# A change to a kernel

A Trainium2 kernel in Tile for eight cores. Each change is traced through the code before it is run; then its result is given, and at the end why.

## The inputs

From the reference program:

~~~python
D_MODEL = 2048
BATCH = 1
SEQ = 256
DEPTH = 2
N_MIXERS = 2
BLOCK = 128
NEG_INF = -1e30
RMS_EPS = 1e-6
FOX_HEAD_DIM = 64
FOX_HEADS = D_MODEL // FOX_HEAD_DIM
FOX_WIDTH = FOX_HEADS * FOX_HEAD_DIM
FOX_IN = 4 * FOX_WIDTH + FOX_HEADS
SWA_HEAD_DIM = 64
SWA_Q_HEADS = D_MODEL // SWA_HEAD_DIM
SWA_KV_HEADS = SWA_Q_HEADS // 8
SWA_GROUP = SWA_Q_HEADS // SWA_KV_HEADS
SWA_WINDOW = 128
SWA_WIDTH = SWA_Q_HEADS * SWA_HEAD_DIM
SWA_KV_WIDTH = SWA_KV_HEADS * SWA_HEAD_DIM
SWA_IN = 2 * SWA_WIDTH + 2 * SWA_KV_WIDTH
ROPE_THETA = 500000.0
ROT_DIM = SWA_HEAD_DIM // 4
N_FOX_LAYERS = (DEPTH + 1) // 2
N_SWA_LAYERS = DEPTH // 2
kernel_name = "fox_swa_sink_interleaved_gated_hybrid"
_drawn_inputs = setup_float32
def setup_float32(seed: int = 0) -> dict:
    key = jax.random.key(0)
    ks = jax.random.split(key, 10)
    x = jax.random.normal(ks[0], (BATCH, SEQ, D_MODEL), jnp.float32)
    norm_g = 1.0 + 0.02 * jax.random.normal(ks[1], (DEPTH, D_MODEL), jnp.float32)
    fox_w_in = jax.random.normal(ks[2], (N_FOX_LAYERS, D_MODEL, FOX_IN), jnp.float32) * D_MODEL ** -0.5
    fox_b_f = (jnp.linspace(1.0, 6.0, FOX_HEADS, dtype=jnp.float32)[None, :]
               + 0.1 * jax.random.normal(ks[3], (N_FOX_LAYERS, FOX_HEADS), jnp.float32))
    fox_w_out = jax.random.normal(ks[4], (N_FOX_LAYERS, FOX_WIDTH, D_MODEL), jnp.float32) * FOX_WIDTH ** -0.5
    swa_w_in = jax.random.normal(ks[5], (N_SWA_LAYERS, D_MODEL, SWA_IN), jnp.float32) * D_MODEL ** -0.5
    swa_sinks = 0.5 * jax.random.normal(ks[6], (N_SWA_LAYERS, SWA_Q_HEADS), jnp.float32)
    swa_w_out = jax.random.normal(ks[7], (N_SWA_LAYERS, SWA_WIDTH, D_MODEL), jnp.float32) * SWA_WIDTH ** -0.5
    final_g = 1.0 + 0.02 * jax.random.normal(ks[8], (D_MODEL,), jnp.float32)
    return {"x": x, "norm_g": norm_g, "fox_w_in": fox_w_in, "fox_b_f": fox_b_f,
            "fox_w_out": fox_w_out, "swa_w_in": swa_w_in, "swa_sinks": swa_sinks,
            "swa_w_out": swa_w_out, "final_g": final_g}
def setup_float32(seed=0):
    import zlib
    import numpy as np
    out = dict(_drawn_inputs(seed))
    spreads = {}
    factors = {'norm_g': 6.62, 'swa_sinks': 60.662, 'final_g': 8.166}
    for name, (base, spread) in spreads.items():
        noise = np.random.default_rng([zlib.crc32(name.encode()), seed]).standard_normal(out[name].shape)
        drawn = base * np.exp(spread * noise) if base else spread * noise
        out[name] = __import__('jax').numpy.asarray(drawn.astype(out[name].dtype))
    for name, factor in factors.items():
        out[name] = (out[name] * factor).astype(out[name].dtype)
    return out
def setup_inputs():
    return {k: jnp.asarray(v).astype(jnp.bfloat16) for k, v in setup_float32(0).items()}
~~~

## The kernel

This version passes the check below.

~~~python
import numpy as np
from concourse import mybir, bass
import concourse.tile as tile
BF = mybir.dt.bfloat16
F16 = mybir.dt.float16
F32 = mybir.dt.float32
AF = mybir.ActivationFunctionType
ALU = mybir.AluOpType
AX = mybir.AxisListType
NEG = -1e30
EPS = 1e-6
CS = 16.0
ALL8 = ("core_a", "core_b", "hbm")
def input_shard_spec():
    return {
        "fox_w_out": (None, None, ALL8),
        "swa_w_out": (None, None, ALL8),
        "final_g": (ALL8,),
        "x": (None, None, ALL8),
        "norm_g": (None, ALL8),
        "fox_b_f": (None, ALL8),
        "swa_sinks": (None, ALL8),
    }
def _consts():
    p = np.arange(128)
    inv = 500000.0 ** (-np.arange(8, dtype=np.float32) / 8)
    cos = np.zeros((128, 2, 16), np.float32)
    sin = np.zeros((128, 2, 16), np.float32)
    for b in range(2):
        ang = (p + 128 * b).astype(np.float32)[:, None] * inv[None, :].astype(np.float32)
        cos[:, b] = np.concatenate([np.cos(ang), np.cos(ang)], 1)
        sin[:, b] = np.concatenate([-np.sin(ang), np.sin(ang)], 1)
    cf = np.concatenate([cos.reshape(128, 32), sin.reshape(128, 32)], 1).astype(np.float32)
    unit = np.concatenate([np.ones((128, 32)), np.zeros((128, 32))], 1)
    return cf, np.concatenate([cf, unit], 0).astype(np.float32)
def kernel(tc, ins, outs):
    nc = tc.nc
    x_d = ins["x"][0]
    wi1, wi2 = ins["fox_w_in"][0], ins["swa_w_in"][0]
    wo1_d, wo2_d = ins["fox_w_out"][0], ins["swa_w_out"][0]
    out_d = outs[0][0]
    pid = nc.partition_id()
    cf_np, cu_np = _consts()
    cf_d = nc.inline_tensor(cf_np, name="cf_tab")
    cu_d = nc.inline_tensor(cu_np, name="cu_tab")
    DVE, ACT, POOL, PE = nc.vector, nc.scalar, nc.gpsimd, nc.tensor
    SYNC = mybir.DependencyInfo(mybir.DependencyClass.Sync, mybir.DependencyReason.DATA)
    from contextlib import ExitStack
    with ExitStack() as es:
        P = es.enter_context(tc.sbuf_pool(name="sb", bufs=1))
        PS = es.enter_context(tc.psum_pool(name="ps", bufs=8))
        def sb(shape, dt, name):
            return P.tile(shape, dt, name=name)
        def ps(shape, dt, name):
            return PS.tile(shape, dt, name=name, tag="bank")
        SY, SC = nc.sync, nc.scalar
        es.enter_context(tc.manual_schedule(engines=None))
        x_o = sb([128, 2, 256], BF, "x_o")
        ident = sb([128, 128], BF, "ident")
        gc = sb([128, 4], BF, "gc")
        wfo = sb([128, 2, 32], BF, "wfo")
        bf_b = sb([128, 4], BF, "bf_b")
        cf, cu = sb([128, 64], F32, "cf"), sb([128, 64], F32, "cu")
        sk_b = sb([128, 4], BF, "sk_b")
        gf_b = sb([128, 256], BF, "gf_b")
        SY.dma_start(out=x_o[:], in_=x_d.rearrange("(b p) c -> p b c", p=128))
        SC.dma_start(out=gc[:, 0:2], in_=ins["norm_g"][0].rearrange("(m p) -> p m", p=128))
        SC.dma_start(out=bf_b[:], in_=ins["fox_b_f"][0].partition_broadcast(128))
        ACT.preload_act_table_set("natural_log_exp_and_others")
        wqk = sb([128, 2, 8, 2, 256], BF, "wqk")
        wv = sb([128, 2, 8, 256], BF, "wv")
        wg = sb([128, 2, 8, 256], BF, "wg")
        wo1 = sb([128, 2, 8, 256], BF, "wo1")
        w2 = sb([128, 2, 8, 320], BF, "w2")
        w2g = sb([128, 2, 8, 256], BF, "w2g")
        wo2 = sb([128, 2, 8, 256], BF, "wo2")
        def rows(w):
            return w.rearrange("(r m p) c -> p m r c", p=128, m=2)
        wq_v = rows(wi1[:, bass.ds(pid * 256, 256)])
        wk_v = rows(wi1[:, bass.ds(pid * 256 + 2048, 256)])
        wv_v = rows(wi1[:, bass.ds(pid * 256 + 4096, 256)])
        wg_v = rows(wi1[:, bass.ds(pid * 256 + 6144, 256)])
        kvh = pid // 2
        q2_v = rows(wi2[:, bass.ds(pid * 256, 256)])
        odd = pid % 2
        u2_v = rows(wi2[:, bass.ds(kvh * 64 + odd * 256 + 2048, 64)])
        g2_v = rows(wi2[:, bass.ds(pid * 256 + 2560, 256)])
        wo1_v, wo2_v = rows(wo1_d), rows(wo2_d)
        quarters = [(m, slice(4 * j, 4 * j + 4)) for m in range(2) for j in range(2)]
        queue = []
        def load(out, in_, behind=None):
            d = SY.dma_start(out=out, in_=in_)
            queue.append(d)
            if behind is None and len(queue) > 4:
                behind = queue[-5]
            if behind is not None:
                tc.add_manual_dep(d.ins, behind.ins.name, SYNC)
        m, s = quarters[0]
        load(wqk[:, m, s, 0, :], wq_v[:, m, s, :])
        SY.dma_start(out=wfo[:], in_=wi1[bass.ds(pid * 256, 256), 8192:8224].rearrange("(m p) c -> p m c", p=128))
        load(wqk[:, m, 0:2, 1, :], wk_v[:, m, 0:2, :])
        wz = sb([128, 256], BF, "wz")
        DVE.memset(wz[:], 0.0)
        mask_c, mask_w, tri_b = (sb([128, 128], BF, n) for n in ("mask_c", "mask_w", "tri_b"))
        cosA, sinA = sb([128, 2, 5, 16], F32, "cosA"), sb([128, 2, 5, 16], F32, "sinA")
        mask2 = mask_c[:].unsqueeze(1).to_broadcast([128, 2, 128])
        mc4 = sb([128, 4, 129], BF, "mc4")
        mw4 = sb([128, 4, 128], BF, "mw4")
        kP = sb([128, 4, 256], F16, "kP")
        vP = sb([128, 2, 4, 128], F16, "vP")
        qP = sb([128, 4, 256], F16, "qP")
        CT = sb([128, 2, 128], F16, "CT")
        sum_row = [(1 - h % 2) * 64 + (h // 2) * 32 for h in range(4)]
        k2P = sb([128, 2, 256], F16, "k2P")
        v2P = [sb([128, 4, 64], F16, f"v2P{b}") for b in range(2)]
        mhalf = sb([128, 2], F32, "mhalf")
        ones_b = sb([128, 1], BF, "ones_b")
        ones_w = sb([128, 128], BF, "ones_w")
        ones_s = sb([128, 128], BF, "ones_s")
        ch = sb([128, 128], F16, "ch")
        cmul = sb([128, 2], F32, "cmul")
        cadd = sb([128, 2], F32, "cadd")
        DVE.memset(ones_s[:], 1.0 / CS)
        DVE.memset(kP[:], 0.0)
        DVE.memset(vP[:], 0.0)
        DVE.memset(mhalf[:], -0.5)
        DVE.memset(ones_w[:], 1.0)
        DVE.memset(CT[:], 0.0)
        yall1 = [[sb([128, 8, 128], F16, f"yall1_{b}{m}") for m in range(2)] for b in range(2)]
        xall = [[sb([128, 8, 128], F16, f"xall_{b}{m}") for m in range(2)] for b in range(2)]
        yall2 = [[sb([128, 8, 128], F16, f"yall2_{b}{m}") for m in range(2)] for b in range(2)]
        pall = [sb([128, 8, 1], F32, f"pall_{b}") for b in range(2)]
        fall = [sb([128, 8, 256], BF, f"fall_{b}") for b in range(2)]
        cols2 = [((0, 128), (128, 128)), ((0, 128), (128, 64), (192, 64))]
        sall = [sb([128, 8, len(cols2[b])], F32, f"sall_{b}") for b in range(2)]
        xT = [sb([128, 8, 256], F16, f"xT_{m}") for m in range(2)]
        fxa = sb([128, 8, 10], F32, "fxa")
        uall = [sb([128, 8, 64], F16, f"uall_{b}") for b in range(2)]
        dests = [*uall, *xT, fxa, *yall1[0], *yall1[1], *xall[0], *xall[1], *yall2[0], *yall2[1]]
        cc = es.enter_context(tc.collective(replica_groups=[list(range(8))], shared_outs=[d[:] for d in dests + pall + sall + fall], sems=len(dests) + 5))
        sem_of = {id(d): cc.sems[i] for i, d in enumerate(dests)}
        sem_out = [cc.sems[len(dests):len(dests) + 2], cc.sems[len(dests) + 2:len(dests) + 5]]
        def send(s, ap, src, **pattern):
            return cc.remote_dma_broadcast_einops(ap, src, remote_sem=s, **(pattern or {"repeat": "R p f -> S p R f"}))
        def gather(dst, src, **pattern):
            s = sem_of[id(dst)]
            cc.wait_inc(s, send(s, dst[:], src, **pattern), acquire=[dst[:]])
        def row_diags(r, n, name, pieces):
            dg = sb([128, n, pieces, 128], BF if pieces == 2 else F16, name + "_dg")
            parts = [r]
            if pieces == 2:
                hi, hf, lo = sb([128, n], BF, name + "_hi"), sb([128, n], F32, name + "_hf"), sb([128, n], F32, name + "_lo")
                DVE.tensor_copy(hi[:], r)
                DVE.tensor_tensor(out=lo[:], in0=r, in1=hi[:], op=ALU.subtract)
                DVE.tensor_copy(hf[:], hi[:])
                parts = [hf, lo]
            for b in range(n):
                for i, c in enumerate(parts):
                    DVE.tensor_scalar(out=dg[:, b, i, :], in0=(ident if pieces == 2 else ch)[:], scalar1=c[:, b:b + 1], scalar2=None, op0=ALU.mult)
            return dg
        def row_mm(dst, dg):
            n, pieces = dg.shape[1], dg.shape[2]
            for i in range(pieces):
                PE.matmul(dst[:].rearrange("p (b t) -> p b t", b=n), lhsT=ones_w[:], rhs=dg[:, :, i, :], start=i == 0, stop=i == pieces - 1)
        warm_ps = ps([128, 256], F32, "warm_ps")
        def warm(n):
            for _ in range(n):
                PE.matmul(warm_ps[:], lhsT=wz[:, 0:128], rhs=wz[:], start=True, stop=True)
        def select(out, in_, op, sign, fill):
            POOL.affine_select(out=out[:], in_=in_, compare_op=op, fill=fill, base=0, pattern=[[-sign, 128]], channel_multiplier=sign)
        select(ident, wz[:, 0:128], ALU.not_equal, 1, 1.0)
        select(tri_b, ones_s[:], ALU.is_ge, -1, 0.0)
        select(mask_c, wz[:, 0:128], ALU.is_ge, 1, NEG)
        POOL.memset(ones_b[:], 1.0)
        POOL.memset(cmul[:, 0:1], 1.0 / 2048)
        POOL.memset(cmul[:, 1:2], 64.0 / 2048)
        POOL.memset(cadd[:, 0:1], EPS)
        POOL.memset(cadd[:, 1:2], 64.0 * EPS)
        warm(10)
        gT = sb([128, 4], F32, "gT")
        DVE.tensor_copy(gT[:, 0:2], gc[:, 0:2])
        xTo = sb([128, 2, 256], F16, "xTo")
        for m in range(2):
            pt = ps([128, 256], BF, "xtp")
            for b in range(2):
                PE.transpose(pt[:, b * 128:(b + 1) * 128], x_o[:, b, m * 128:(m + 1) * 128], ident[:])
            x_done = DVE.tensor_scalar(out=xTo[:, m, :], in0=pt[:], scalar1=gT[:, m:m + 1], scalar2=None, op0=ALU.mult)
            if m == 0:
                gather(xT[m], xTo[:, m, :])
                load(wqk[:, 0, 2:4, 1, :], wk_v[:, 0, 2:4, :], x_done)
        warm(5)
        fps = ps([128, 2, 32], F32, "fps")
        for b in range(2):
            for m in range(2):
                PE.matmul(fps[:, b, :], lhsT=xTo[:, m, b * 128:(b + 1) * 128], rhs=wfo[:, m, :], start=m == 0, stop=m == 1)
        fmsg = sb([128, 8, 2, 5], F32, "fmsg")
        ssq = sb([128, 2], F32, "ssq")
        sqj = [sb([128, 256], F32, f"sqj{b}") for b in range(2)]
        for b in range(2):
            sq_done = DVE.scalar_tensor_tensor(out=sqj[b][:], in0=x_o[:, b, :], scalar=1.0, in1=x_o[:, b, :], op0=ALU.mult, op1=ALU.mult, accum_out=ssq[:, b:b + 1])
        DVE.tensor_copy(fmsg[:, :, :, 4], ssq[:].unsqueeze(1).to_broadcast([128, 8, 2]))
        DVE.tensor_copy(fmsg[:, :, :, 0:4], fps[:].rearrange("p b (s h) -> p s b h", s=8))
        gather(fxa, fmsg[:].rearrange("p s b c -> p s (b c)"), rearrange="R P S F -> S P R F")
        POOL.tensor_copy(ch[:], ident[:])
        warm(4)
        qps = ps([128, 2, 256], F32, "qps")
        kps = ps([128, 2, 256], F32, "kps")
        def qk_proj(m, rs, qk):
            dst = (qps, kps)[qk]
            for r in rs:
                for c in range(2):
                    PE.matmul(dst[:, c, :], lhsT=wqk[:, m, r, qk, c * 128:(c + 1) * 128], rhs=xT[m][:, r, :],
                              start=(m == 0 and r == 0 and c == 0), stop=(m == 1 and r == 7 and c == 1))
        fx = sb([128, 2, 5], F32, "fx")
        fx_done = DVE.tensor_reduce(out=fx[:].rearrange("p b c -> p (b c)"), in_=fxa[:].rearrange("p r c -> p c r"), axis=AX.X, op=ALU.add)
        ms = sb([128, 2], F32, "ms")
        rstd = sb([128, 2], F32, "rstd")
        DVE.tensor_scalar(out=ms[:], in0=fx[:, :, 4], scalar1=1.0 / 2048, scalar2=EPS, op0=ALU.mult, op1=ALU.add)
        POOL.tensor_tensor(out=rstd[:], in0=ms[:], in1=mhalf[:], op=ALU.pow)
        z = sb([128, 2, 4], F32, "z")
        for b in range(2):
            z_done = DVE.scalar_tensor_tensor(out=z[:, b, :], in0=fx[:, b, 0:4], scalar=rstd[:, b:b + 1], in1=bf_b[:], op0=ALU.mult, op1=ALU.add)
        az = sb([128, 2, 4], F32, "az")
        nz = sb([128, 2, 4], F32, "nz")
        POOL.tensor_scalar(out=nz[:], in0=z[:], scalar1=-1.0, scalar2=None, op0=ALU.mult)
        gather(xT[1], xTo[:, 1, :])
        DVE.tensor_tensor(out=az[:], in0=z[:], in1=nz[:], op=ALU.min)
        POOL.memset(qP[:], 0.0)
        for h, r0 in enumerate(sum_row):
            POOL.memset(qP[r0:r0 + 3, h, :], -CS)
        select(mask_w, wz[:, 0:128], ALU.is_gt, -1, NEG)
        m, s = quarters[1]
        load(wqk[:, m, s, 0, :], wq_v[:, m, s, :], sq_done)
        load(wqk[:, m, s, 1, :], wk_v[:, m, s, :])
        for m, s in quarters[:2]:
            load(wv[:, m, s, :], wv_v[:, m, s, :])
        for i, w_v in enumerate((wq_v, wk_v)):
            for m, s in quarters[2:]:
                load(wqk[:, m, s, i, :], w_v[:, m, s, :], (sq_done if i == 0 else None) if s.start == 0 else (z_done if i == 0 else None))
        SY.dma_start(out=gc[:, 2:4], in_=ins["norm_g"][1].rearrange("(m p) -> p m", p=128))
        SY.dma_start(out=sk_b[:], in_=ins["swa_sinks"][0].partition_broadcast(128))
        for w_t, view, qs in ((wv, wv_v, quarters[2:]), (wg, wg_v, quarters), (wo1, wo1_v, quarters)):
            for m, s in qs:
                load(w_t[:, m, s, :], view[:, m, s, :])
        w2_parts = [lambda m, behind=None, j=j: load(w2[:, m, 4 * j:4 * j + 4, 0:256], q2_v[:, m, 4 * j:4 * j + 4, :], behind) for j in range(2)]
        w2_parts.append(lambda m, behind=None: load(w2[:, m, :, 256:320], u2_v[:, m, :, :], behind))
        for part in w2_parts:
            part(0)
        SY.dma_start(out=cf[:], in_=cf_d[:, :])
        SY.dma_start(out=cu[:], in_=cu_d[bass.ds(odd * 128, 128), :])
        xg_done = []
        ez = sb([128, 2, 4], F32, "ez")
        ACT.activation(out=ez[:], in_=az[:], func=AF.Exp)
        lz = sb([128, 2, 4], F32, "lz")
        ACT.activation(out=lz[:], in_=ez[:], func=AF.Ln, bias=1.0)
        ACT.preload_act_table_set("exp_and_others")
        dg1 = row_diags(rstd[:], 2, "r1", 2)
        LF = sb([128, 2, 3, 4], BF, "LF")
        lf, lr = sb([128, 2, 4], F32, "lf"), sb([128, 2, 4], F32, "lr")
        DVE.scalar_tensor_tensor(out=lf[:], in0=z[:], scalar=0.0, in1=lz[:], op0=ALU.min, op1=ALU.subtract)
        DVE.tensor_copy(LF[:, :, 0, :], lf[:])
        DVE.tensor_tensor(out=lr[:], in0=lf[:], in1=LF[:, :, 0, :], op=ALU.subtract)
        DVE.tensor_copy(LF[:, :, 1, :], lr[:])
        DVE.tensor_tensor(out=LF[:, :, 2, :], in0=lr[:], in1=LF[:, :, 1, :], op=ALU.subtract)
        lfb = [LF[:, b].rearrange("p i h -> p (i h)") for b in range(2)]
        cps = ps([128, 2, 12], F32, "cps")
        rps = ps([128, 256], F32, "rps")
        rbc = sb([128, 256], F32, "rbc")
        cs, rem = sb([128, 2, 4], F32, "cs"), sb([128, 2, 4], F32, "rem")
        def sums():
            PE.matmul(cps[:, 0, :], lhsT=tri_b[:], rhs=lfb[0], start=True, stop=False)
            PE.matmul(cps[:, 1, :], lhsT=ones_s[:], rhs=lfb[0], start=False, stop=False)
            PE.matmul(cps[:, 1, :], lhsT=tri_b[:], rhs=lfb[1], start=False, stop=True)
            DVE.tensor_reduce(out=cs[:], in_=cps[:].rearrange("p b (i h) -> p b h i", i=3), axis=AX.X, op=ALU.add)
            def piece(i, e):
                return CT[:, :, (1 - e) * 64 + i:(1 - e) * 64 + i + 33:32], slice(e, 4, 2)
            src = cs
            for i in range(3):
                for e in range(2):
                    dst, hs = piece(i, e)
                    DVE.tensor_copy(dst, src[:, :, hs])
                if i < 2:
                    for e in range(2):
                        dst, hs = piece(i, e)
                        DVE.tensor_tensor(out=rem[:, :, hs], in0=src[:, :, hs], in1=dst, op=ALU.subtract)
                    src = rem
        def sum_rows():
            cpt = ps([128, 256], F16, "cpt")
            for b in range(2):
                PE.transpose(cpt[:, b * 128:(b + 1) * 128], CT[:, b, :], ch[:])
            for h, r0 in enumerate(sum_row):
                ACT.activation(out=kP[r0:r0 + 3, h, :], in_=cpt[r0:r0 + 3, :], func=AF.Copy)
        for j in range(2):
            for i in range(2):
                qk_proj(0, range(4 * j, 4 * j + 4), i)
        row_mm(rps, dg1)
        ACT.activation(out=rbc[:], in_=rps[:], func=AF.Copy)
        POOL.tensor_copy(mc4[:, :, 0:128], mask_c[:].unsqueeze(1).to_broadcast([128, 4, 128]))
        POOL.tensor_copy(mc4[:, :, 128], sk_b[:])
        POOL.tensor_copy(mw4[:, :, 1:128], mask_w[:, 1:128].unsqueeze(1).to_broadcast([128, 4, 127]))
        POOL.tensor_copy(mw4[:, :, 0], sk_b[:])
        vps = [ps([128, 256], F32, f"vps{b}") for b in range(2)]
        def v_proj(m, rs):
            for r in rs:
                for b in range(2):
                    PE.matmul(vps[b][:], lhsT=xT[m][:, r, b * 128:(b + 1) * 128], rhs=wv[:, m, r, :],
                              start=(m == 0 and r == 0), stop=(m == 1 and r == 7))
        v_proj(0, range(8))
        sums()
        qk_proj(1, range(8), 0)
        sum_rows()
        qk_proj(1, range(8), 1)
        def halves_out(dst, src, c, scale):
            for e in range(2):
                r = slice(e * 64, e * 64 + 64)
                DVE.scalar_tensor_tensor(out=dst[r, 2 * c + e, :], in0=src[r, c, :], scalar=scale, in1=rbc[r], op0=ALU.mult, op1=ALU.mult)
        def v_out(b):
            src = vps[b][:].rearrange("p (r e d) -> p r e d", r=2, e=2)
            for e in range(2):
                ACT.activation(out=vP[:, b, e::2, e * 64:e * 64 + 64], in_=src[:, :, e, :], func=AF.Copy, scale=rstd[:, b:b + 1])
        class Gate:
            def __init__(self, name):
                self.h, self.t, self.g = (sb([128, 128], F32, name + n) for n in "htg")
            def mm(self, w, b, c, xs, between=None):
                self.gp = ps([128, 128], F32, "gp")
                for m in range(2):
                    if m == 1 and between is not None:
                        between()
                    for r in range(8):
                        PE.matmul(self.gp[:], lhsT=w[:, m, r, c * 128:(c + 1) * 128], rhs=xs(m, r), start=(m == 0 and r == 0), stop=(m == 1 and r == 7))
                return self
            def half(self, r_row, tanh=True):
                DVE.scalar_tensor_tensor(out=self.h[:], in0=self.gp[:], scalar=0.5, in1=r_row, op0=ALU.mult, op1=ALU.mult)
                if tanh:
                    self.tanh()
                return self
            def tanh(self):
                ACT.activation(out=self.t[:], in_=self.h[:], func=AF.Tanh)
            def out(self, eng=DVE):
                if eng is DVE:
                    DVE.scalar_tensor_tensor(out=self.g[:], in0=self.t[:], scalar=1.0, in1=self.h[:], op0=ALU.add, op1=ALU.mult)
                else:
                    POOL.tensor_tensor(out=self.g[:], in0=self.t[:], in1=self.h[:], op=ALU.mult)
                    POOL.tensor_tensor(out=self.g[:], in0=self.g[:], in1=self.h[:], op=ALU.add)
        def gate1(b, c):
            return Gate(f"g1_{b}{c}").mm(wg, b, c, lambda m, r: xT[m][:, r, b * 128:(b + 1) * 128]).half(rbc[:, b * 128:(b + 1) * 128])
        class Pair:
            def __init__(self, b, c, lay):
                self.b, self.c, self.lay, self.h0 = b, c, lay, 2 * c
                self.name = f"a{lay}_{b}{c}"
                self.nk = 128 * (b + 1) + (1 if lay == 2 and b == 0 else 0)
                self.k0 = 1 if lay == 2 and b == 1 else 0
                self.n = 128 * (b + 1)
                self.e = sb([128, 2, self.nk], F16, self.name + "_e")
                self.p = sb([128, 2, self.n], F16, self.name + "_p") if lay == 2 else self.e
                self.ngm, self.sums, self.rc = (sb([128, 2], F32, self.name + n) for n in ("_ngm", "_sum", "_rc"))
                if self.k0:
                    POOL.memset(self.p[:, :, 0:1], 0.0)
            def mm(self):
                b, h0 = self.b, self.h0
                sp = self.sp = ps([128, 2, self.nk], F32, "sp")
                if self.lay == 1:
                    for i in range(2):
                        PE.matmul(sp[:, i, :], lhsT=qP[:, h0 + i, b * 128:(b + 1) * 128], rhs=kP[:, h0 + i, 0:self.n], start=i == 0, stop=False)
                    PE.matmul(sp[:, :, b * 128:], lhsT=ident[:], rhs=mask2, start=False, stop=True)
                    return
                if b == 0:
                    PE.matmul(sp[:], lhsT=ident[:], rhs=mc4[:, h0:h0 + 2, :], start=True, stop=False)
                else:
                    PE.matmul(sp[:, :, 0:128], lhsT=ident[:], rhs=mw4[:, h0:h0 + 2, :], start=True, stop=False)
                    PE.matmul(sp[:, :, 128:256], lhsT=ident[:], rhs=mask2, start=False, stop=False)
                for i in range(2):
                    PE.matmul(sp[:, i, self.k0:self.n], lhsT=q2T[b][:, self.c, :], rhs=k2P[:, i, self.k0:self.n], start=False, stop=i == 1)
            def red(self):
                DVE.tensor_reduce(out=self.ngm[:], in_=self.sp[:], axis=AX.X, op=ALU.max, negate=True)
            def exp(self):
                for i in range(2):
                    ACT.activation(out=self.e[:, i, :], in_=self.sp[:, i, :], func=AF.Exp, bias=self.ngm[:, i:i + 1], accum_out=self.sums[:, i:i + 1])
            def norm(self):
                DVE.reciprocal(self.rc[:], self.sums[:])
                for i in range(2):
                    DVE.tensor_scalar(out=self.p[:, i, self.k0:self.n], in0=self.e[:, i, self.k0:self.n], scalar1=self.rc[:, i:i + 1], scalar2=None, op0=ALU.mult)
            def tr(self, on_act):
                nb = self.b + 1
                self.pT = sb([128, 2, nb, 128], F16, self.name + "_pT")
                tp = ps([128, 2, nb, 128], F16, "tp")
                for i in range(2):
                    for kb in range(nb):
                        PE.transpose(tp[:, i, kb, :], self.p[:, i, kb * 128:(kb + 1) * 128], ch[:])
                if on_act:
                    ACT.activation(out=self.pT[:], in_=tp[:], func=AF.Copy)
                else:
                    DVE.tensor_copy(self.pT[:], tp[:])
            def values(self):
                self.yp = ps([128, 128], F32, "yp")
                for i in range(2):
                    for kb in range(self.b + 1):
                        v = vP[:, kb, self.h0 + i, :] if self.lay == 1 else v2P[kb][:].rearrange("p (e a) d -> p e (a d)", e=2)[:, i, :]
                        PE.matmul(self.yp[:], lhsT=v, rhs=self.pT[:, i, kb, :], start=(i == 0 and kb == 0), stop=(i == 1 and kb == self.b))
            def send(self, gate, dst):
                ys = sb([128, 128], F16, self.name + "_ys")
                self.done = DVE.tensor_tensor(out=ys[:], in0=self.yp[:], in1=gate.g[:], op=ALU.mult)
                gather(dst[self.b][self.c], ys[:])
        halves_out(qP, qps, 0, 0.125)
        halves_out(qP, qps, 1, 0.125)
        halves_out(kP, kps, 0, 1.0)
        halves_out(kP, kps, 1, 1.0)
        v_proj(1, range(4))
        a00, a01, a10, a11 = [Pair(b, c, 1) for b in range(2) for c in range(2)]
        a00.mm(), a10.mm()
        a00.red(), a00.exp()
        a01.mm(), a11.mm()
        a10.red()
        a01.red(), a01.exp()
        a00.norm()
        a11.red()
        a01.norm()
        v_proj(1, range(4, 8))
        v_out(0)
        a10.exp()
        g00 = gate1(0, 0)
        a11.exp()
        a00.tr(False)
        a01.tr(False)
        g00.out()
        a10.norm()
        v_out(1)
        g01 = gate1(0, 1)
        a00.values(), a00.send(g00, yall1)
        a11.norm()
        g01.out()
        a01.values(), a01.send(g01, yall1)
        w2_parts[0](1, a01.done)
        for tab, i in ((cosA, 0), (sinA, 32)):
            POOL.tensor_copy(tab[:, :, 0:4, :], cf[:, i:i + 32].rearrange("p (b f) -> p b f", b=2).unsqueeze(2).to_broadcast([128, 2, 4, 16]))
            POOL.tensor_copy(tab[:, :, 4, :], cu[:, i:i + 32].rearrange("p (b f) -> p b f", b=2))
        a10.tr(False)
        g10 = gate1(1, 0)
        a11.tr(True)
        g10.out()
        a10.values(), a10.send(g10, yall1)
        w2_parts[1](1, a10.done)
        g11 = gate1(1, 1)
        a11.values()
        g11.out()
        a11.send(g11, yall1)
        w2_parts[2](1, a11.done)
        x1b = [[sb([128, 128], F16, f"x1b_{b}{c}") for c in range(2)] for b in range(2)]
        sq = [[sb([128, 128], BF, f"sq_{b}{c}") for c in range(2)] for b in range(2)]
        DVE.tensor_copy(gT[:, 2:4], gc[:, 2:4])
        sent = [None, None]
        def out1(b, c, between=None):
            op = ps([128, 128], F32, "op")
            PE.matmul(op[:], lhsT=x_o[:, b, c * 128:(c + 1) * 128], rhs=ident[:], start=True, stop=False)
            for m in range(2):
                if m == 1 and between is not None:
                    between()
                for r in range(8):
                    PE.matmul(op[:], lhsT=wo1[:, m, r, c * 128:(c + 1) * 128], rhs=yall1[b][m][:, r, :], start=False, stop=(m == 1 and r == 7))
            xg = sb([128, 128], F16, f"xg_{b}{c}")
            xg_done.append(DVE.tensor_scalar(out=xg[:], in0=op[:], scalar1=gT[:, 2 + c:3 + c], scalar2=None, op0=ALU.mult))
            ACT.activation(out=sq[b][c][:], in_=op[:], func=AF.Square)
            ACT.activation(out=x1b[b][c][:], in_=op[:], func=AF.Copy)
            if c == 0:
                gather(xall[b][c], xg[:])
            else:
                s1 = sem_of[id(xall[b][1])]
                sent[b] = s1, send(s1, xall[b][1][:], xg[:])
        def part_sum(b):
            pp = ps([128, 1], F32, "pp")
            for c in range(2):
                PE.matmul(pp[:], lhsT=sq[b][c][:], rhs=ones_b[:], start=c == 0, stop=c == 1)
            part = sb([128, 1], F32, f"part_{b}")
            DVE.tensor_copy(part[:], pp[:])
            s1, inc = sent[b]
            cc.wait_inc(s1, inc + send(s1, pall[b][:], part[:]), acquire=[xall[b][1][:], pall[b][:]])
        POOL.memset(k2P[:], 0.0)
        for b in range(2):
            POOL.memset(v2P[b][:], 0.0)
        out1(0, 0)
        out1(0, 1)
        out1(1, 0, lambda: part_sum(0))
        out1(1, 1)
        for i, (m, s) in enumerate(quarters):
            load(w2g[:, m, s, :], g2_v[:, m, s, :], xg_done[3] if i < 2 else None)
        q2T, rb2, qks, kk = [None, None], [None, None], [None, None], [None, None]
        def rstd_pow(tot, name):
            ms_, r2 = sb([128, 2], F32, name + "_m"), sb([128, 2], F32, name)
            DVE.scalar_tensor_tensor(out=ms_[:], in0=cmul[:], scalar=tot, in1=cadd[:], op0=ALU.mult, op1=ALU.add)
            POOL.tensor_tensor(out=r2[:], in0=ms_[:], in1=mhalf[:], op=ALU.pow)
            return r2
        def rstd2(b):
            ss = sb([128, 1], F32, f"ss2_{b}")
            DVE.tensor_reduce(out=ss[:], in_=pall[b][:, :, 0], axis=AX.X, op=ALU.add)
            return rstd_pow(ss[:], f"r2_{b}")
        qps2, kvps2 = [None, None], [None, None]
        def qkv2(b, m, between=None):
            if m == 0:
                qps2[b], kvps2[b] = ps([128, 256], F32, "qp"), ps([128, 64], F32, "kvp")
            for r in range(8):
                if r == 5 and between is not None:
                    between()
                for dst, w in ((qps2[b], w2[:, m, r, 0:256]), (kvps2[b], w2[:, m, r, 256:320])):
                    PE.matmul(dst[:], lhsT=xall[b][m][:, r, :], rhs=w, start=(m == 0 and r == 0), stop=(m == 1 and r == 7))
        def rope_u(b, r2):
            kvp = kvps2[b]
            qk = sb([128, 5, 64], F16, f"qk_{b}")
            DVE.tensor_scalar(out=qk[:, 4, :], in0=kvp[:], scalar1=r2[:, 0:1], scalar2=None, op0=ALU.mult)
            ra, rr = sb([128, 5, 16], F32, f"ra_{b}"), sb([128, 5, 16], F32, f"rr_{b}")
            done = rope(DVE, b, slice(4, 5), qk, ra, rr)
            gather(uall[b], qk[:, 4, :])
            qks[b] = qk, ra, rr
            return done
        def rope(eng, b, hs, qk, ra, rr):
            eng.tensor_tensor(out=ra[:, hs], in0=qk[:, hs, 0:16], in1=cosA[:, b, hs], op=ALU.mult)
            eng.tensor_tensor(out=rr[:, hs, 0:8], in0=qk[:, hs, 8:16], in1=sinA[:, b, hs, 0:8], op=ALU.mult)
            eng.tensor_tensor(out=rr[:, hs, 8:16], in0=qk[:, hs, 0:8], in1=sinA[:, b, hs, 8:16], op=ALU.mult)
            return eng.tensor_tensor(out=qk[:, hs, 0:16], in0=ra[:, hs], in1=rr[:, hs], op=ALU.add)
        def rope_q(b, r2):
            qk, ra, rr = qks[b]
            ACT.activation(out=qk[:, 0:4, :], in_=qps2[b][:].rearrange("p (h d) -> p h d", h=4), func=AF.Copy, scale=r2[:, 1:2])
            rope(POOL, b, slice(0, 4), qk, ra, rr)
        def kv_in(b):
            kk[b] = sb([128, 2, 64], F16, f"kk_{b}")
            DVE.tensor_copy(kk[b][:], uall[b][:, bass.ds(kvh * 2, 1), :].to_broadcast([128, 2, 64]))
            POOL.tensor_copy(v2P[b][:, 0::3, :], uall[b][:, bass.ds(kvh * 2 + 1, 1), :].to_broadcast([128, 2, 64]))
        def row2(b, dg):
            rp2 = ps([128, 128], F32, "rp2")
            row_mm(rp2, dg)
            rb2[b] = sb([128, 128], F32, f"rb2_{b}")
            ACT.activation(out=rb2[b][:], in_=rp2[:], func=AF.Copy)
        def qk_transpose(b):
            ktp, qtp = ps([128, 128], F16, "ktp"), ps([128, 2, 128], F16, "qtp")
            for m in range(2):
                PE.transpose(qtp[:, m, :], qks[b][0][:, 2 * m:2 * m + 2, :].rearrange("p h d -> p (h d)"), ch[:])
            PE.transpose(ktp[:], kk[b][:].rearrange("p h d -> p (h d)"), ch[:])
            q2 = sb([128, 2, 128], F16, f"q2T_{b}")
            ACT.activation(out=q2[:], in_=qtp[:], func=AF.Copy)
            for e in range(2):
                DVE.tensor_copy(k2P[e * 64:e * 64 + 64, e, b * 128:(b + 1) * 128], ktp[e * 64:e * 64 + 64, :])
            q2T[b] = q2
        def gate2(b, c, between=None):
            return Gate(f"g2_{b}{c}").mm(w2g, b, c, lambda m, r: xall[b][m][:, r, :], between)
        class Out2:
            def __init__(self, b, n, fs):
                self.b, self.n, self.fs = b, n, fs
                c0, self.w = cols2[b][n]
                self.cols = slice(c0, c0 + self.w)
            def mm(self, m):
                b, c0 = self.b, self.cols.start
                if m == 0:
                    self.fp = ps([128, self.w], F32, "fp")
                    PE.matmul(self.fp[:], lhsT=x1b[b][c0 // 128][:], rhs=ch[:, c0 % 128:c0 % 128 + self.w], start=True, stop=False)
                for r in range(8):
                    PE.matmul(self.fp[:], lhsT=yall2[b][m][:, r, :], rhs=wo2[:, m, r, self.cols], start=False, stop=(m == 1 and r == 7))
            def send(self):
                b, n = self.b, self.n
                fm, fj = sb([128, self.w], BF, f"fm_{b}{n}"), sb([128, self.w], BF, f"fj_{b}{n}")
                DVE.tensor_tensor(out=fm[:], in0=self.fp[:], in1=gf_b[:, self.cols], op=ALU.mult)
                ACT.activation(out=fj[:], in_=self.fp[:], func=AF.Square, accum_out=self.fs[:, n:n + 1])
                s, dst = sem_out[b][n], fall[b][:, :, self.cols]
                inc = send(s, dst, fm[:])
                if n < len(cols2[b]) - 1:
                    cc.wait_inc(s, inc, acquire=[dst])
                else:
                    cc.wait_inc(s, inc + send(s, sall[b][:], self.fs[:]), acquire=[dst, sall[b][:]])
            def run(self):
                self.mm(0), self.mm(1), self.send()
        def total(b):
            ms_ = sb([128, 1], F32, f"msf_{b}")
            ss = sb([128, 1], F32, f"ssf_{b}")
            DVE.tensor_reduce(out=ss[:], in_=sall[b][:], axis=AX.XY, op=ALU.add)
            DVE.tensor_scalar(out=ms_[:], in0=ss[:], scalar1=1.0 / 2048, scalar2=EPS, op0=ALU.mult, op1=ALU.add)
            return ms_
        def finish(b):
            n = 8 * len(cols2[b])
            ss, sj, ln, rf = (sb([128, n], F32, f"{nm}_{b}") for nm, n in (("ssf", 1), ("sj", n), ("lnf", 1), ("rf", 1)))
            ACT.activation(out=sj[:], in_=sall[b][:].rearrange("p r c -> p (r c)"), func=AF.Copy, accum_out=ss[:])
            ACT.activation(out=ln[:], in_=ss[:], func=AF.Ln, scale=1.0 / 2048, bias=cadd[:, 0:1])
            ACT.activation(out=rf[:], in_=ln[:], func=AF.Exp, scale=-0.5)
            return rf
        def store(b, rf, q, r0, n):
            o = sb([128, n * 256], BF, f"o_{b}_{r0}")
            DVE.tensor_scalar(out=o[:], in0=fall[b][:, r0:r0 + n].rearrange("p r c -> p (r c)"), scalar1=rf[:, 0:1], scalar2=None, op0=ALU.mult)
            q.dma_start(out=out_d[b * 128:(b + 1) * 128, r0 * 256:(r0 + n) * 256], in_=o[:])
        b00, b01, b10, b11 = [Pair(b, c, 2) for b in range(2) for c in range(2)]
        r20 = rstd2(0)
        qkv2(0, 0, lambda: part_sum(1))
        dg20 = row_diags(r20[:, 0:1], 1, "r20", 1)
        qkv2(0, 1)
        r21 = rstd2(1)
        rope_u(0, r20)
        rope_q(0, r20)
        qkv2(1, 0)
        row2(0, dg20)
        dg21 = row_diags(r21[:, 0:1], 1, "r21", 1)
        qkv2(1, 1)
        kv_in(0)
        u_done = rope_u(1, r21)
        load(gf_b[:], ins["final_g"][:].partition_broadcast(128), u_done)
        for i, (m, s) in enumerate(quarters):
            load(wo2[:, m, s, :], wo2_v[:, m, s, :], u_done if i < 3 else None)
        rope_q(1, r21)
        qk_transpose(0)
        row2(1, dg21)
        g20 = gate2(0, 0)
        b00.mm(), b01.mm()
        b00.red(), b00.exp()
        kv_in(1)
        b01.red()
        g20.half(rb2[0][:], False)
        g21 = gate2(0, 1, lambda: qk_transpose(1))
        b01.exp()
        g21.half(rb2[0][:], False)
        b00.norm()
        b10.mm(), b11.mm()
        g20.tanh(), g21.tanh()
        b00.tr(True)
        b10.red(), b10.exp()
        b01.norm()
        g20.out(POOL), g21.out(POOL)
        fs0, fs1 = (sb([128, len(cols2[b])], F32, f"fs_{b}") for b in range(2))
        def first_values():
            b00.values(), b00.send(g20, yall2)
            b01.tr(True)
            b11.red(), b11.exp()
        g30 = gate2(1, 0, first_values)
        b01.values()
        b10.norm()
        b01.send(g21, yall2)
        g30.half(rb2[1][:])
        g30.out(POOL)
        g31 = gate2(1, 1, lambda: b10.tr(True))
        b11.norm()
        g31.half(rb2[1][:])
        f00 = Out2(0, 0, fs0)
        f00.mm(0)
        b11.tr(False)
        b10.values(), b10.send(g30, yall2)
        f00.mm(1)
        g31.out()
        ACT.preload_act_table_set("natural_log_exp_and_others")
        b11.values(), b11.send(g31, yall2)
        f00.send()
        Out2(0, 1, fs0).run()
        Out2(1, 0, fs1).run()
        Out2(1, 1, fs1).run()
        rf0 = sb([128, 1], F32, "rf_0")
        POOL.tensor_tensor(out=rf0[:], in0=total(0)[:], in1=mhalf[:, 0:1], op=ALU.pow)
        Out2(1, 2, fs1).run()
        store(0, rf0, SY, 0, 4), store(0, rf0, SY, 4, 4)
        rf1 = finish(1)
        for i in range(4):
            store(1, rf1, (SY, SC)[i % 2], 2 * i, 2)
~~~

## The check

Each version is built for the chip and then run in the instruction-level simulator with its race detector on. The run must end, and the outputs must be finite and agree with the reference within bounds. A version can fail by a data race, a semaphore race, a deadlock, NaN or inf, wrong values, a read of memory that it has not written, or a refusal by the build. The simulator fills memory that was never written with NaN and refuses most reads of bytes that still belong to an earlier tile. Tile gives a tile its slot at its first write; tiles of one tag take their slots in the order in which the code first writes them, while other ready work may be reordered; a deadlock over slots is found when the kernel is built. The race detector takes semaphore waits and drains, with what follows from them, as order. Queue order serves between TensorE's matmuls and transposes, except in the row-tile case below; on another engine it does not order a compute instruction's write after an earlier compute instruction's read, whatever the distance. It also counts as data races, when nothing orders them, two engines on one PSUM bank and 32-partition quadrant, reads included; two matmuls from different row tiles of one tiling mode into one bank and quadrant; and two Pool instructions in which different Q7 cores both read or both write the same 16 partitions, the cores being counted from each operand's start partition. A wait on an engine's compute instruction covers its earlier compute instructions. Most reads of SBUF or PSUM bytes last written under another tensor's name are refused, padding included.

## Change 1, to the kernel above

~~~diff
--- before.py
+++ after.py
@@ -434,7 +434,7 @@
         for tab, i in ((cosA, 0), (sinA, 32)):
             POOL.tensor_copy(tab[:, :, 0:4, :], cf[:, i:i + 32].rearrange("p (b f) -> p b f", b=2).unsqueeze(2).to_broadcast([128, 2, 4, 16]))
             POOL.tensor_copy(tab[:, :, 4, :], cu[:, i:i + 32].rearrange("p (b f) -> p b f", b=2))
-        a10.tr(False)
+        a10.tr(True)
         g10 = gate1(1, 0)
         a11.tr(True)
         g10.out()
@@ -479,8 +479,8 @@
             POOL.memset(v2P[b][:], 0.0)
         out1(0, 0)
         out1(0, 1)
-        out1(1, 0, lambda: part_sum(0))
-        out1(1, 1)
+        out1(1, 0)
+        out1(1, 1, lambda: part_sum(0))
         for i, (m, s) in enumerate(quarters):
             load(w2g[:, m, s, :], g2_v[:, m, s, :], xg_done[3] if i < 2 else None)
         q2T, rb2, qks, kk = [None, None], [None, None], [None, None], [None, None]
@@ -546,18 +546,18 @@
                 self.b, self.n, self.fs = b, n, fs
                 c0, self.w = cols2[b][n]
                 self.cols = slice(c0, c0 + self.w)
-            def mm(self, m):
+            def mm(self, m, rs=range(8)):
                 b, c0 = self.b, self.cols.start
-                if m == 0:
+                if m == 0 and rs.start == 0:
                     self.fp = ps([128, self.w], F32, "fp")
                     PE.matmul(self.fp[:], lhsT=x1b[b][c0 // 128][:], rhs=ch[:, c0 % 128:c0 % 128 + self.w], start=True, stop=False)
-                for r in range(8):
+                for r in rs:
                     PE.matmul(self.fp[:], lhsT=yall2[b][m][:, r, :], rhs=wo2[:, m, r, self.cols], start=False, stop=(m == 1 and r == 7))
             def send(self):
                 b, n = self.b, self.n
                 fm, fj = sb([128, self.w], BF, f"fm_{b}{n}"), sb([128, self.w], BF, f"fj_{b}{n}")
                 DVE.tensor_tensor(out=fm[:], in0=self.fp[:], in1=gf_b[:, self.cols], op=ALU.mult)
-                ACT.activation(out=fj[:], in_=self.fp[:], func=AF.Square, accum_out=self.fs[:, n:n + 1])
+                ACT.activation(out=fj[:], in_=self.fp[:], func=AF.Square, scale=2048 ** -0.5, accum_out=self.fs[:, n:n + 1])
                 s, dst = sem_out[b][n], fall[b][:, :, self.cols]
                 inc = send(s, dst, fm[:])
                 if n < len(cols2[b]) - 1:
@@ -566,17 +566,11 @@
                     cc.wait_inc(s, inc + send(s, sall[b][:], self.fs[:]), acquire=[dst, sall[b][:]])
             def run(self):
                 self.mm(0), self.mm(1), self.send()
-        def total(b):
-            ms_ = sb([128, 1], F32, f"msf_{b}")
-            ss = sb([128, 1], F32, f"ssf_{b}")
-            DVE.tensor_reduce(out=ss[:], in_=sall[b][:], axis=AX.XY, op=ALU.add)
-            DVE.tensor_scalar(out=ms_[:], in0=ss[:], scalar1=1.0 / 2048, scalar2=EPS, op0=ALU.mult, op1=ALU.add)
-            return ms_
         def finish(b):
             n = 8 * len(cols2[b])
             ss, sj, ln, rf = (sb([128, n], F32, f"{nm}_{b}") for nm, n in (("ssf", 1), ("sj", n), ("lnf", 1), ("rf", 1)))
             ACT.activation(out=sj[:], in_=sall[b][:].rearrange("p r c -> p (r c)"), func=AF.Copy, accum_out=ss[:])
-            ACT.activation(out=ln[:], in_=ss[:], func=AF.Ln, scale=1.0 / 2048, bias=cadd[:, 0:1])
+            ACT.activation(out=ln[:], in_=ss[:], func=AF.Ln, bias=cadd[:, 0:1])
             ACT.activation(out=rf[:], in_=ln[:], func=AF.Exp, scale=-0.5)
             return rf
         def store(b, rf, q, r0, n):
@@ -601,9 +595,8 @@
         for i, (m, s) in enumerate(quarters):
             load(wo2[:, m, s, :], wo2_v[:, m, s, :], u_done if i < 3 else None)
         rope_q(1, r21)
-        qk_transpose(0)
         row2(1, dg21)
-        g20 = gate2(0, 0)
+        g20 = gate2(0, 0, lambda: qk_transpose(0))
         b00.mm(), b01.mm()
         b00.red(), b00.exp()
         kv_in(1)
@@ -620,35 +613,38 @@
         b01.norm()
         g20.out(POOL), g21.out(POOL)
         fs0, fs1 = (sb([128, len(cols2[b])], F32, f"fs_{b}") for b in range(2))
-        def first_values():
-            b00.values(), b00.send(g20, yall2)
-            b01.tr(True)
-            b11.red(), b11.exp()
-        g30 = gate2(1, 0, first_values)
-        b01.values()
+        g30 = gate2(1, 0)
+        b11.red(), b11.exp()
+        b00.values(), b00.send(g20, yall2)
+        b01.tr(True)
         b10.norm()
-        b01.send(g21, yall2)
         g30.half(rb2[1][:])
         g30.out(POOL)
-        g31 = gate2(1, 1, lambda: b10.tr(True))
+        g31 = gate2(1, 1, b01.values)
+        b01.send(g21, yall2)
+        b10.tr(True)
         b11.norm()
         g31.half(rb2[1][:])
         f00 = Out2(0, 0, fs0)
-        f00.mm(0)
+        f00.mm(0, range(4))
         b11.tr(False)
+        f00.mm(0, range(4, 8))
         b10.values(), b10.send(g30, yall2)
-        f00.mm(1)
+        f00.mm(1, range(4))
         g31.out()
         ACT.preload_act_table_set("natural_log_exp_and_others")
         b11.values(), b11.send(g31, yall2)
+        f00.mm(1, range(4, 8))
         f00.send()
         Out2(0, 1, fs0).run()
         Out2(1, 0, fs1).run()
         Out2(1, 1, fs1).run()
         rf0 = sb([128, 1], F32, "rf_0")
-        POOL.tensor_tensor(out=rf0[:], in0=total(0)[:], in1=mhalf[:, 0:1], op=ALU.pow)
+        ms0 = sb([128, 1], F32, "ms_0")
+        DVE.tensor_reduce(out=ms0[:], in_=sall[0][:], axis=AX.XY, op=ALU.add)
+        POOL.tensor_scalar(out=rf0[:], in0=ms0[:], scalar1=EPS, scalar2=-0.5, op0=ALU.add, op1=ALU.pow)
         Out2(1, 2, fs1).run()
-        store(0, rf0, SY, 0, 4), store(0, rf0, SY, 4, 4)
+        store(0, rf0, SY, 0, 2), store(0, rf0, SY, 2, 3), store(0, rf0, SY, 5, 3)
         rf1 = finish(1)
         for i in range(4):
             store(1, rf1, (SY, SC)[i % 2], 2 * i, 2)
~~~

### Trace

1. The hunks in order.
   - `a10.tr(True)`: the PSUM copy of tile `tp` into `a1_10_pT` moves from DVE to ACT.
   - `part_sum(0)` moves from `out1(1, 0)` into `out1(1, 1)`: tag `bank` tile `pp`, `part_0`, the second send to `pall[0]`.
   - `Out2.mm` gains `rs`; tile `fp` and its start matmul fall under a new condition.
   - `Square` gains `scale=2048 ** -0.5`; `total` goes, and `finish` drops its Ln scale.
   - `qk_transpose(0)` moves into `gate2(0, 0)`: tiles `qtp`, `ktp`, writes of `q2T_0`, `k2P`.
   - The tail reorders `first_values`, `b01.values`, `b01.send`, `b10.tr`, and splits `f00.mm` into four.
   - `rf0` comes from new tile `ms_0` through a Pool `tensor_scalar`; the first stores split 2, 3, 3.

2. `a10.tr(True)`: ACT reads `tp` F16 [128,2,2,128], 1024 bytes per partition, inside one bank, and writes SBUF F16. The ACT order becomes a10 copy, g10 tanh, a11 copy. The copy needs only transposes already ahead of `gate1(1, 0)` on TensorE, and those need `a10.norm`, earlier still. No later item on ACT feeds it, so this closes.

3. `part_sum(0)`: is `sent[0]` set, and are both squares written? `out1(0, 1)` sets `sent[b] = s1, send(...)` and both `sq[0][c]` come from the first two calls. `pp` is now first written after `op` of (1,1). Does DVE block on `pall[0]` before supplying its own part? `DVE.tensor_copy(part[:], pp[:])` precedes `xg` of (1,1), and `rstd2(0)` comes after both. Every core therefore posts its part before waiting. The combined `inc + send(...)` on `s1` still acquires both `xall[0][1]` and `pall[0]`, so the semaphore's total is unchanged. `part_sum(1)` still runs inside `qkv2(0, 0)`, after `sent[1]` exists.

4. `qk_transpose(0)` inside `gate2(0, 0)`: `between` runs at m == 1. Is `q2T[0]` assigned when `b00.mm()` builds? `gate2` returns first, so yes. `kk[0]` comes from `kv_in(0)`, and `qks[0]` is completed by `rope_q(0)`, both earlier. The open group in `gp` and the transposes use separate tiles; the Trainium skill's PSUM page says a first matmul clears bits only in its own bank and quadrants, so `gp`'s partial sum survives.

5. Slots, with eight `bank` tiles, in first-write order from layer 1's end: tp10, gp10, tp11, yp10, gp11, yp11, op00, op01, op10, op11, pp0, qp0, kvp0, pp1, qp1, kvp1, rp2_0, rp2_1, gp00, qtp0, ktp0, sp00, sp01, gp01, qtp1, ktp1, sp10, sp11, tp00, gp30, yp00, tp01, gp31, yp01, tp10, fp00, tp11, yp10, yp11, then four more `fp`.
   - A conservative test takes the tile eight places back. qtp0 follows qp0, read by ACT in `rope_q(0)`. sp01 follows qp1, read by `rope_q(1)`. qtp1 and ktp1 follow rp2_0 and rp2_1, copied by ACT earlier.
   - sp10 follows gp00, read by `g20.half`, which precedes it on DVE. gp30 follows sp00, finished by `b00.exp`. yp00 follows sp01, finished by `b01.exp`. tp01 follows gp01 and `g21.half`.
   - gp31 and yp01 follow qtp1 and ktp1. tp10 follows sp10 and `b10.exp`. fp00 follows sp11 and `b11.exp`, which now stands just after g30's matmuls.
   - tp11 follows tp00; yp10 follows gp30 and `g30.half`; yp11 follows yp00 and `b00.send`; the last `fp` tiles follow tp01, gp31, yp01, tp10. Every reader stands earlier in its queue and needs no later TensorE work, so no slot cycle forms.

6. Queue cycles in the tail.
   - DVE: b11.red, b00.send, b10.norm, g30.half, b01.send, b11.norm, g31.half, b11's copy, b10.send, g31.out, b11.send.
   - ACT: b00 copy, b10.exp, b11.exp, b01 copy, g30 tanh, b10 copy, g31 tanh.
   - TensorE: g30, b00.values, b01 transposes, g31 first half, b01.values, g31 second half, b10 transposes, f00 quarter, b11 transposes, and so on.
   - Does `b01.values` inside g31 wait on something behind it? It needs the ACT b01 copy, which follows b11.exp, which needs `b11.red` from sp11 only. It does not.
   - `b10.tr` needs `b10.norm`, ahead of `g30.half`.
   - Across cores, f00's m = 0 needs `yall2[0][0]`, sent before g31; its m = 1 needs `yall2[0][1]`, sent by `b01.send` before any f00 matmul. No core holds back its send for f00, so the engines drain.

7. `Out2.mm` counts. `mm(0, range(4))` creates `fp` and starts with the x1b matmul; `mm(0, range(4, 8))` has start 4 and skips creation; `mm(1, range(4))` fails `m == 0`; the last piece stops at r = 7. That gives 1 + 4 + 4 + 4 + 4 = 17 matmuls, one start and one stop. The default `range(8)` gives the same 17 to the other calls. The transposes and value groups between them have their own banks.

8. Norm scaling. Square now yields x²/2048, accumulated in fp32, so `sall` holds shares of the mean. `finish(1)` takes Ln(ss + 1e-6) and Exp(-0.5·ln), the old value. For b = 0, `ms_0` sums [128,8,2] with `AX.XY`, then (ms + EPS)^-0.5 on Pool. Both operands lie in SBUF, as Pool needs. Is the opcode pair accepted there? Printed lines already use Pool `tensor_scalar` with immediates and Pool `pow` in `tensor_tensor`; the Trainium skill does not say for the pair. Nothing printed refuses it, though it stays a small residual. The Pool read follows DVE's write through Tile's tracked dependency.

9. Names and stores. `ms_0` and `rf_0` are unique, since `finish` runs for b = 1 only. Stores cover r 0:2, 2:5, 5:8, columns 0:512, 512:1280, 1280:2048, into `o_0_0`, `o_0_2`, `o_0_5`; 4096 bytes in all, as before. `fall[0]` is acquired in both column pieces before the reads. `total` had no other caller.

10. Weighing. No step leads to a failure. The riskiest new access is `b01.values` inside g31, closed by `b01.tr(True)` standing ahead of it with only earlier DVE and ACT work behind it. The residual is Pool's add-then-pow form. The forecast is a pass.

Verdict before the run: it passes the check (chance of passing: 88 in 100).

### Result

The version was refused by the build.

~~~text
AssertionError: tensor_scalar on nc.gpsimd: op0=add and op1=pow must each be one of bypass, add, subtract, mult, max, min, is_equal, is_gt, is_ge, is_le, is_lt, the Pool engine's TENSOR_SCALAR op set (neuron-cc: NCC_IXCG966 "Instruction engine check failed (Pool)"; a bit-vector op pair is a Vector-engine-only form there, NCC_IBIR766). not_equal and the bit-vector ops run on nc.vector.tensor_scalar; divide, pow, mod and abs_max on neither engine's tensor_scalar
~~~

## Trying a fix

The message refuses a `tensor_scalar` on `nc.gpsimd` with op0=add and op1=pow: each must be in a listed set, and `pow` is not in it. The only such line is change 1's `POOL.tensor_scalar(out=rf0[:], in0=ms0[:], scalar1=EPS, scalar2=-0.5, op0=ALU.add, op1=ALU.pow)`. Step 8 raised the pair and let it pass on the strength of Pool `pow` in `tensor_tensor`, which is another instruction. A repair has to supply (ms0 + EPS)^-0.5 without `pow` in a `tensor_scalar` of either engine. Pool can add EPS with a one-op `tensor_scalar` and then raise to `mhalf[:, 0:1]`, as the kernel did before. Keeping both on Pool preserves the change's single DVE instruction. No other printed `tensor_scalar` uses `pow`.

~~~diff
--- before.py
+++ after.py
@@ -643,5 +643,7 @@
         ms0 = sb([128, 1], F32, "ms_0")
         DVE.tensor_reduce(out=ms0[:], in_=sall[0][:], axis=AX.XY, op=ALU.add)
-        POOL.tensor_scalar(out=rf0[:], in0=ms0[:], scalar1=EPS, scalar2=-0.5, op0=ALU.add, op1=ALU.pow)
+        me0 = sb([128, 1], F32, "me_0")
+        POOL.tensor_scalar(out=me0[:], in0=ms0[:], scalar1=EPS, scalar2=None, op0=ALU.add)
+        POOL.tensor_tensor(out=rf0[:], in0=me0[:], in1=mhalf[:, 0:1], op=ALU.pow)
         Out2(1, 2, fs1).run()
         store(0, rf0, SY, 0, 2), store(0, rf0, SY, 2, 3), store(0, rf0, SY, 5, 3)
~~~

The add is in the listed set and has the one-op form that `nz` already uses; the `pow` returns to the `tensor_tensor` form that `rstd` uses. Tile `me_0` has a fresh name and costs 4 bytes per partition before padding. Both Pool instructions start at partition 0, and the second waits for the first. The remaining risk is a fault in the reordered tail that the build had not reached; the slot and queue orders look closed. Chance of passing: 87 in 100.

The patched version passed the check.

The run confirms that the build now accepts both instructions and that the version passes; it was not run on a chip. The patch cures the fault. "as the kernel did before" fits only the power: `total(b)` added EPS on DVE. Step 8 leaned also on Pool `tensor_scalar` with immediates. The patch gives up the one-instruction fusion on Pool. A DVE `tensor_scalar` adding EPS was another place. The run tested the reordered tail together with the other hunks, none of them alone.

## Why change 1 failed

The deciding rule comes from the build's message: each ALU op must belong to the op set of the instruction and engine that carry it. Before the change, `total(b)` used only mult and add in its DVE `tensor_scalar`, and the power was a Pool `tensor_tensor` against `mhalf[:, 0:1]`. That separation kept these lines legal until the change folded the add and the power together.

On a chip. The build refuses this version, so no program exists and nothing reaches a chip.

The trace in hindsight. Step 8 went wrong. It asked the right question, "Is the opcode pair accepted there?", then answered "Nothing printed refuses it, though it stays a small residual", and step 10 carried that residual into a pass. It closed on the absence of a rule, and joined two separate precedents, neither of which shows pow as a `tensor_scalar` op.

The printed code gave a strong hint. The only Pool `tensor_scalar` in the first kernel is `nz`, with `op0=ALU.mult`. All its uses of `ALU.pow`, in `rstd`, `rstd_pow` and `rf0`, are `tensor_tensor` against the tile `mhalf` of -0.5 or one column of it, where an immediate would be shorter. The op set itself is not printed before the run, so the hint raises the risk without proving it.

Steps 5 and 7 hold on a recount: the eight-back slot table and the 17 matmuls of `f00`. The patched version keeps the reordering that they examine, and it passed.

To carry over. When a change gives an instruction a new ALU op, alone or fused with another, check each op against the op set of that instruction on that engine. A precedent for pow in Pool `tensor_tensor` does not carry over to `tensor_scalar`, which by the message takes pow on neither Pool nor the Vector engine.
